# A change to a kernel

A Trainium2 kernel in Tile. Each change is traced through the code before it is run; then its result is given, and at the end why.

## The inputs

From the reference program:

~~~python
D_MODEL = 1024
BATCH = 1
SEQ = 256
DEPTH = 1
PLE_DIM = 256
EPS = 1e-6
SSD_HEADS = 16
SSD_HEAD_DIM = 64
SSD_INNER = SSD_HEADS * SSD_HEAD_DIM
SSD_GROUPS = 2
SSD_STATE = 64
SSD_CONV = 4
SSD_CHUNK = 128
SSD_CONV_CH = SSD_INNER + 2 * SSD_GROUPS * SSD_STATE
ATT_HEADS = 16
ATT_HEAD_DIM = 64
ATT_INNER = ATT_HEADS * ATT_HEAD_DIM
MOBA_BLOCK = 256
MOBA_TOPK = 3
MOBA_QCHUNK = 16
ROPE_THETA = 10000.0
IN_SPLITS = (SSD_INNER, SSD_CONV_CH, SSD_HEADS, ATT_INNER, ATT_INNER, ATT_INNER, D_MODEL, D_MODEL)
IN_WIDTH = 7440
N_GROUPS = 4
EXPERTS_PER_GROUP = 8
TOPK_IN_GROUP = 2
D_EXPERT = 256
kernel_name = "hybrid_ssd_moba_hiermoe_block"
~~~

The reference program's inputs, by name, type and shape:

~~~text
x: float32 [1, 256, 1024]
p: float32 [1, 1, 256, 256]
positions: int32 [1, 256]
attn_norm_w: float32 [1, 1024]
w_in: float32 [1, 1024, 7440]
conv_w: float32 [1, 4, 1280]
conv_b: float32 [1, 1280]
dt_bias: float32 [1, 16]
a_log: float32 [1, 16]
d_skip: float32 [1, 16]
ssd_norm_w: float32 [1, 1024]
w_ssd_out: float32 [1, 1024, 1024]
w_attn_out: float32 [1, 1024, 1024]
w_out: float32 [1, 1024, 1024]
moe_norm_w: float32 [1, 1024]
w_router_group: float32 [1, 1024, 4]
b_router_group: float32 [1, 4]
w_router_expert: float32 [1, 1024, 32]
b_router_expert: float32 [1, 32]
w_exp_gate: float32 [1, 4, 8, 1024, 256]
w_exp_up: float32 [1, 4, 8, 1024, 256]
w_exp_down: float32 [1, 4, 8, 256, 1024]
ple_norm_w: float32 [1, 1024]
w_ple: float32 [1, 256, 1024]
w_ple_gate: float32 [1, 1024, 1024]
final_norm_w: float32 [1024]
~~~

## The kernel

This version passes the check below. Parts that the changes do not touch are left out, as marked.

~~~python
from collections import deque
import numpy as np
import concourse.bass as bass
import concourse.tile as tile
from concourse import mybir
from concourse.bass import ds
F32 = mybir.dt.float32
F32R = mybir.dt.float32r
BF16 = mybir.dt.bfloat16
I32 = mybir.dt.int32
U32 = mybir.dt.uint32
AF = mybir.ActivationFunctionType
OP = mybir.AluOpType
AX = mybir.AxisListType
ET = mybir.EngineType
PSUM = bass.MemoryType.PSUM
DRAM = bass.MemoryType.DRAM
P = 128
D = 1024
S = 256
NT = S // P
NK = D // P
NE = 32
CAP = 32
PREFETCH = {117: 2, 133: 4, 149: 2, 153: 2, 161: 2, 165: 2, 172: 3}
SPLIT_AHEAD = 2
SPLIT_UNTIL = 28
LOAD_AHEAD = 4
LOAD_UNTIL = 24
NPRE = 19
FIRST = 1
NT1 = ((6, 0), (7, 0))
OUT_ACT = 384
EARLY_SPLITS = 4
SPLIT_FIRST = 60
PLE_AT = 84
NRING = 21
NROUND = S // CAP
MAXOV = 16
EPS = 1e-6
NPAGE = 24
NQUART = 4
BIG = -1.0e30
MAGIC = 12582912.0
IN_CHUNKS = (
    [("t0", 2304, 464), ("bc", 2048, 256), ("x0", 1024, 512), ("x1", 1536, 512)]
    + [(f"t{i}", 2304 + 464 + 448 * (i - 1), 448) for i in range(1, 6)]
    + [("t6", 5008, 384)]
    + [("z0", 0, 512), ("z1", 512, 512)]
    + [("gs0", 5392, 512), ("gs1", 5904, 512), ("ga0", 6416, 512), ("ga1", 6928, 512)]
)
def columns(widths):
    at, o = {}, 0
    for n, w in widths:
        at[n] = (o, w)
        o += w
    return at, o
CST, CSTW = columns((("slot1", 32), ("io32", 32), ("gid", 32), ("io16", 16), ("eid", 1), ("r32", 8)))
PAR, PARW = columns((("mnw", 8), ("rnw", 8), ("pnw", 8), ("br", 36)))
EARLY, EARLYW = columns((("triu", 128), ("zero", 128), ("cmask", 128), ("ones", 128), ("invf", 32),
                         ("cw", 40), ("cb", 10), ("snw", 8), ("dskip", 8), ("alog", 16), ("dtb", 16)))
CSAW = EARLY["cw"][0]
def two_over_pi_parts():
    from fractions import Fraction
    two_pi = Fraction("6.28318530717958647692528676655900576839433879875021164194988918461563281257241799725606965")
    r = 1 / two_pi
    parts = []
    e = -2
    for _ in range(6):
        q = Fraction(2) ** (e - 11)
# ... lines 71 to 75 left out
def split_row_blocks(w, cols):
    out = []
    for c0, cw in cols:
        for h in range(2):
            out.append(w[h * 512:(h + 1) * 512, c0:c0 + cw].reshape(4, P, cw).transpose(1, 0, 2).reshape(-1))
    return np.concatenate(out)
def feature_cols(v):
    return v.reshape(-1, P).T
def lay_out(a):
# ... lines 85 to 88 left out
    def put(n, v):
        m, d = (CST, c) if n in CST else (EARLY, ca)
        d[:, m[n][0]:m[n][0] + m[n][1]] = v
# ... lines 92 to 99 left out
    put("eid", i[:, None])
    put("r32", CAP * np.arange(1, 9))
    f = lambda n: np.asarray(a[n])[0]
    every = lambda v: np.broadcast_to(v, (P, len(v)))
    par = np.concatenate([
        f("moe_norm_w").reshape(P, NK),
# ... lines 106 to 118 left out
    return {
# ... lines 120 to 138 left out
        "w_u": f("w_exp_up").reshape(NE, D, 256),
        "w_d": f("w_exp_down").reshape(NE, 256, D),
    }
def build(tc, nc, A, out):
    from contextlib import ExitStack
    with ExitStack() as ctx:
        ctx.enter_context(tc.manual_schedule(engines={ET.SP}))
        emit(ctx, tc, nc, A, out)
def emit(ctx, tc, nc, A, out):
    V, SC, PE, G, SP = nc.vector, nc.scalar, nc.tensor, nc.gpsimd, nc.sync
    kp = ctx.enter_context(tc.tile_pool(name="keep", bufs=1))
    sm = ctx.enter_context(tc.tile_pool(name="small", bufs=2))
    pgp = ctx.enter_context(tc.tile_pool(name="pages", bufs=NPAGE))
    qp = ctx.enter_context(tc.tile_pool(name="quarter", bufs=NQUART))
    psp = ctx.enter_context(tc.tile_pool(name="psum", bufs=1, space=PSUM))
    drp = ctx.enter_context(tc.tile_pool(name="dram", bufs=1, space=DRAM))
    def pg(shape, name, dt=F32):
        return pgp.tile([P] + shape, dt, tag="pg", name=name)
    def qt(shape, name, dt=F32):
        return qp.tile([P] + shape, dt, tag="qt", name=name)
    def acc(name, n=2):
        return [psp.tile([P, 512], F32, tag="acc", name=f"{name}_{i}", bufs=4) for i in range(n)]
    def ps1(shape, name, parts=P, dt=F32):
        return psp.tile([parts] + shape, dt, tag="s", name=name, bufs=2)
    def ps2(shape, name, parts=P, dt=F32):
        return psp.tile([parts] + shape, dt, tag="pt", name=name, bufs=1)
    def ps3(shape, name, parts=P):
        return psp.tile([parts] + shape, F32, tag="o", name=name, bufs=1)
    mm = lambda o, l, r, start, stop: PE.matmul(o, l, r, start=start, stop=stop, skip_group_check=True)
    def mmh(o, l, r, start, stop):
        with tc.high_priority(offset=FIRST):
            mm(o, l, r, start, stop)
    def late(f):
        return lambda *a, **k: tc.keep_in_program_order(f(*a, **k))
    cst = kp.tile([P, CSTW], F32, name="cst")
    par = kp.tile([P, PARW], F32, name="par")
    C = lambda n: cst[:, CST[n][0]:CST[n][0] + CST[n][1]]
    R = lambda n: par[:, PAR[n][0]:PAR[n][0] + PAR[n][1]]
    x_sb = pg([NT, D], "x_sb")
    early = pg([2048], "early")
    E_ = lambda n: early[:, EARLY[n][0]:EARLY[n][0] + EARLY[n][1]]
    eo = [EARLYW]
    def et(shape, parts=P):
        n = int(np.prod(shape))
        a = early[0:parts, eo[0]:eo[0] + n]
        eo[0] += n
        assert eo[0] <= 2048
        if len(shape) == 1:
            return a
        names = "abcd"[:len(shape)]
        return a.rearrange(f"p ({' '.join(names)}) -> p {' '.join(names)}", **dict(zip(names, shape)))
    xn = pg([NT, D], "xn")
    spread = lambda n: bass.AP(tensor=A[n].tensor, offset=A[n].offset, ap=[[0, P], [1, D]])
    ident = kp.tile([P, P], F32, name="ident")
    anb = pg([D], "anb")
    for c in range(2):
        SP.dma_start(x_sb[:, 0, 512 * c:512 * c + 512], A["x"][0:P, 512 * c:512 * c + 512])
    SP.dma_start(ident, A["ident"])
    SP.dma_start(anb, spread("anw"))
    blocks = []
    off = 0
# ... lines 200 to 211 left out
    def w_load(b):
        n, h, src, off, cw = blocks[b]
        t = pg([4, cw], f"wr{b}")
        raws[b] = t
        tf = t.rearrange("p k c -> p (k c)")
        for o, n in ((0, 2 * cw), (2 * cw, 2 * cw)) if b == 0 else ((0, 4 * cw),):
            SP.dma_start(tf[:, o:o + n], bass.AP(tensor=A[src].tensor, offset=A[src].offset + off + o,
                                                 ap=[[4 * cw, P], [1, n]]))
            if b == 0 and o == 0:
                SP.dma_start(x_sb[:, 1, :], A["x"][P:2 * P, :])
    def split(hi, lo, raw, pieces, scales=None):
        n = raw.shape[1]
        if scales is not None:
            for i in range(n):
                sc = scales[:, i:i + 1]
                SC.activation(hi[:, i], raw[:, i], AF.Copy, scale=sc)
                V.scalar_tensor_tensor(lo[:, i], raw[:, i], sc, hi[:, i].bitcast(F32), op0=OP.mult, op1=OP.subtract)
            return
        st = n // pieces
        for i in range(pieces):
            split_rows(hi, lo, raw, slice(i * st, (i + 1) * st))
    def split_rows(hi, lo, raw, s):
        SC.copy(hi[:, s], raw[:, s])
        V.tensor_tensor(lo[:, s], raw[:, s], hi[:, s].bitcast(F32), op=OP.subtract)
    def w_split(b):
        cw = blocks[b][4]
        his[b], los[b] = pg([4, cw], f"wh{b}", F32R), pg([4, cw], f"wl{b}", F32R)
        with tc.high_priority(offset=SPLIT_FIRST if b > 2 else 1):
            split(his[b], los[b], raws.pop(b), 2)
    w_load(0)
    w_load(1)
    pos_i = kp.tile([P, NT], I32, name="pos_i")
    SP.dma_start(pos_i, A["pos"])
    rank_c = kp.tile([P, 2 * P], BF16, name="rank_c")
    SP.dma_start(rank_c, A["rank_c"])
    SP.dma_start(early[:, 0:CSAW], A["csa"])
    SP.dma_start(early[:, CSAW:EARLYW], A["par1"])
    SP.dma_start(cst, A["cst"])
    SP.dma_start(par, A["par"])
    mhalf = kp.tile([P, 4], F32, name="mhalf")
    G.memset(mhalf, -0.5)
    def rms_inv(ss, n, scale, eps, name, E=V):
        v = sm.tile([P, n], F32, name="v" + name, tag="rv")
        r = sm.tile([P, n], F32, name="r" + name, tag="rr")
        E.tensor_scalar(v, ss, scale, eps, op0=OP.mult, op1=OP.add)
        G.tensor_tensor(r, v, mhalf[:, 0:n], op=OP.pow)
        return r
    hT_hi, hT_lo = pg([NK, S], "hT_hi", F32R), pg([NK, S], "hT_lo", F32R)
    inv1 = {}
    def norm_factor(t):
        if t == 0:
            ss = sm.tile([P, 2], F32, name="ss0")
            SC.activation(xn[:, t, 0:512], x_sb[:, t, 0:512], AF.Square, accum_out=ss[:, 0:1])
            V.tensor_tensor_reduce(out=xn[:, t, 512:D], in0=x_sb[:, t, 512:D], in1=x_sb[:, t, 512:D], scale=1.0,
                                   scalar=0.0, op0=OP.mult, op1=OP.add, accum_out=ss[:, 1:2])
            tot = sm.tile([P, 1], F32, name="tot0")
            V.tensor_tensor(tot, ss[:, 0:1], ss[:, 1:2], op=OP.add)
        else:
            for j in range(2):
                s = slice(512 * j, 512 * j + 512)
                G.tensor_tensor(xn[:, t, s], x_sb[:, t, s], anb[:, s], op=OP.mult)
            tot = sm.tile([P, 1], F32, name="tot1")
            SC.activation(pg([D], "sq1"), x_sb[:, t, :], AF.Square, accum_out=tot)
        inv1[t] = rms_inv(tot, 1, 1.0 / D, EPS, f"a{t}")
    def norm_scale(t):
        for j in range(2):
            s = slice(512 * j, 512 * j + 512)
            if t:
                SC.activation(xn[:, t, s], xn[:, t, s], AF.Copy, scale=inv1[t])
            else:
                V.scalar_tensor_tensor(xn[:, t, s], x_sb[:, t, s], inv1[t], anb[:, s], op0=OP.mult, op1=OP.mult)
    def norm_transpose(t, j, between=lambda: None):
        ts_ = slice(t * P, (t + 1) * P)
        pt = ps1([4, P], f"hTp{t}{j}")
        for k4 in range(4):
            k = 4 * j + k4
            PE.transpose(pt[:, k4, :], xn[:, t, k * P:(k + 1) * P], ident)
        between()
        ks = slice(4 * j, 4 * j + 4)
        SC.copy(hT_hi[:, ks, ts_], pt)
        V.tensor_tensor(hT_lo[:, ks, ts_], pt, hT_hi[:, ks, ts_].bitcast(F32), op=OP.subtract)
    start = tc.manual_schedule(engines={ET.PE, ET.Activation, ET.DVE})
    start.__enter__()
    def row_splits(b):
        his[b], los[b] = (pg([4, blocks[b][4]], f"w{i}{b}", F32R) for i in "hl")
        rows = iter(range(4))
        def some_rows():
            i = next(rows)
            split_rows(his[b], los[b], raws[b], slice(i, i + 1))
            if i == 3:
                raws.pop(b)
        return some_rows
# ... lines 304 to 312 left out
    CW = lambda tap, f: cwh[:, tap * 10 + f:tap * 10 + f + 1]
    CB = lambda f: cwh[:, 40 + f:41 + f]
    trig = {}
    def emit_trig():
        W = NT * 32
        work = pg([2048], "trig")
        a12 = work[:, 0:2 * W].rearrange("p (a w) -> p a w", a=2)
        pr = work[:, 2 * W:14 * W].rearrange("p (c w) -> p c w", c=6)
        rd = work[:, 14 * W:26 * W].rearrange("p (c w) -> p c w", c=6)
        ang, fr = (work[:, i * W:(i + 1) * W] for i in (26, 27))
        q, r2 = (work[:, i * W:(i + 2) * W].rearrange("p (a w) -> p a w", a=2) for i in (28, 30))
        posf = sm.tile([P, NT], F32, name="posf", tag="posf")
        late(V.tensor_copy)(posf, pos_i)
# ... lines 326 to 332 left out
        V.tensor_scalar(rd, pr, MAGIC, MAGIC, op0=OP.add, op1=OP.subtract)
        V.tensor_tensor(pr, pr, rd, op=OP.subtract)
# ... lines 335 to 337 left out
        V.tensor_scalar(r2, q, MAGIC, MAGIC, op0=OP.add, op1=OP.subtract)
        V.tensor_tensor(q, q, r2, op=OP.subtract)
        V.tensor_scalar(q, q, 0.4999999, -0.4999999, op0=OP.min, op1=OP.max)
        cs = et([NT, 64])
        sn = et([NT, 64])
        for i, dst in enumerate((cs, sn)):
            SC.activation(dst[:, :, 32:64], q[:, i].rearrange("p (t f) -> p t f", t=NT), AF.Sin, scale=2.0 * np.pi)
        V.tensor_copy(cs[:, :, 0:32], cs[:, :, 32:64])
        V.tensor_scalar(sn[:, :, 0:32], sn[:, :, 32:64], -1.0, None, op0=OP.mult)
        trig["cs"], trig["sn"] = cs, sn
    T = {}
    def fm_chunk(b0, nf, rhs_hi, rhs_lo, name):
        ps = [t.rearrange("p (f s) -> p f s", f=2) for t in acc(name, nf // 2)]
        for h in range(2):
            ensure(b0 + h)
# ... lines 353 to 365 left out
    def tm_chunk(b0, cw, name):
        ps = acc(name)
        order = [(h, t) for h in range(2) for t in range(NT)]
        for h, t in sorted(order, key=lambda a: a[1]) if b0 == 0 else order:
            ensure(b0 + h, 0 if b0 == 0 and t == 0 else None)
            hi, lo = his[b0 + h], los[b0 + h]
# ... lines 372 to 390 left out
    def ensure(b, ahead=None):
        if ahead is None:
            ahead = SPLIT_AHEAD if b < SPLIT_UNTIL else 1
        while splitted[0] <= min(b + ahead, len(blocks) - 1):
            while loaded[0] <= min(splitted[0] + (LOAD_AHEAD if b < LOAD_UNTIL else 1), len(blocks) - 1):
                w_load(loaded[0])
                loaded[0] += 1
            w_split(splitted[0])
            splitted[0] += 1
    def conv_silu(ps, raw, u, f0, nf, name):
        for i in range(nf // 2):
            SC.copy(raw[:, 2 * i:2 * i + 2], ps[i])
        for f in range(nf):
            SC.activation(u[:, f, :], ps[f // 2][:, f % 2, :], AF.Identity, scale=CW(3, f0 + f), bias=CB(f0 + f))
        for f in range(nf):
            for d in (1, 2, 3):
                V.scalar_tensor_tensor(u[:, f, d:S], raw[:, f, 0:S - d], CW(3 - d, f0 + f), u[:, f, d:S],
                                       op0=OP.mult, op1=OP.add)
        SC.activation(raw, u, AF.Tanh)
        V.scalar_tensor_tensor(u, raw, 1.0, u, op0=OP.add, op1=OP.mult)
    def ev_bc():
        ssd_s = pg([4, 512], "ssd_s")
        T["ssd_s"] = ssd_s
        raw = ssd_s[:, 0].rearrange("p (f s) -> p f s", f=2)
        T["bc"] = ssd_s[:, 1].rearrange("p (f s) -> p f s", f=2)
        conv_silu(T.pop("ps_bc"), raw, T["bc"], 8, 2, "bc")
    def ev_x(c):
        if c == 0:
            T["xraw"] = pg([NK, S], "xraw")
            T["xs"] = pg([NK, S], "xsT")
        s = slice(4 * c, 4 * c + 4)
        conv_silu(T.pop(f"ps_x{c}"), T["xraw"][:, s], T["xs"][:, s], 4 * c, 4, f"x{c}")
        if c == 1:
            T.pop("xraw")
    def ev_t(i):
# ... lines 426 to 433 left out
        while a < cw:
# ... lines 435 to 438 left out
            for t in range(NT):
                SC.copy(T[w][:, t, g % D:g % D + n], ps[t][:, a:a + n])
            a += n
            g += n
    def ev_z(c):
        ps = T.pop(f"ps_z{c}")
        if c == 0:
            T["gz"] = pg([NK, S], "gz")
        for i in range(2):
            g = T["gz"][:, 4 * c + 2 * i:4 * c + 2 * i + 2]
            SC.activation(g, ps[i], AF.Tanh, scale=0.5)
            V.scalar_tensor_tensor(g, g, 1.0, ps[i], op0=OP.add, op1=OP.mult)
    def ev_g(n, c):
        ps = T.pop(f"ps_{n}{c}")
        if c == 0:
            T["t" + n] = pg([NK, S], "t" + n)
        for i in range(2):
            SC.activation(T["t" + n][:, 4 * c + 2 * i:4 * c + 2 * i + 2], ps[i], AF.Tanh, scale=0.5)
# ... lines 457 to 462 left out
        SC.activation(u, ab, AF.Exp, scale=-1.0)
        V.tensor_scalar(d, u, 2.0, None, op0=OP.add)
        V.reciprocal(d, d)
        V.tensor_tensor(s, u, d, op=OP.mult)
        V.tensor_tensor(z, s, s, op=OP.mult)
# ... lines 468 to 470 left out
        V.scalar_tensor_tensor(q, q, 2.0, s, op0=OP.add, op1=OP.mult)
# ... lines 472 to 478 left out
    def ssd():
# ... lines 480 to 497 left out
        scr = drp.tile([16, NT, P], F32, name="scr")
        SP.dma_start(scr, acT)
        LT = []
# ... lines 501 to 530 left out
        XC = pg([NT, D], "XC")
# ... lines 532 to 575 left out
    def ssd_norm():
# ... lines 577 to 587 left out
        sc_ = sm.tile([P, 4], F32, name="ssqc", bufs=1)
# ... lines 589 to 600 left out
        for j in range(2):
            s = slice(4 * j, 4 * j + 4)
            SC.copy(hi[:, s], y[:, s])
            V.tensor_tensor(lo[:, s], y[:, s], hi[:, s].bitcast(F32), op=OP.subtract)
        T["yn_hi"], T["yn_lo"] = hi, lo
        yield
    def rope(w):
        src = T.pop(w)
        dst = pg([NK, S], f"rT{w}")
        for t in range(NT):
            xv = src[:, t, :].rearrange("p (h d) -> p h d", d=64)
# ... lines 612 to 621 left out
            for j in range(2):
                pt = ps2([4, P], f"rt{w}{t}{j}")
                for f in range(4):
                    PE.transpose(pt[:, f, :], t1f[:, (4 * j + f) * P:(4 * j + f + 1) * P], ident)
                SC.copy(dst[:, 4 * j:4 * j + 4, t * P:(t + 1) * P], pt)
                yield
        T[f"r{w}"] = dst
    cm0 = E_("cmask")
    cm1 = early[:, EARLY["zero"][0]:EARLY["zero"][0] + 256]
    def attention():
        qT, kT, v = T.pop("r0"), T.pop("r1"), T.pop(2)
        OT_hi, OT_lo = pg([NK, S], "OT_hi", F32R), pg([NK, S], "OT_lo", F32R)
        H = 16
        pexp, ptT, po = {}, {}, {}
        def scores(h):
            f, b = h // 2, slice(64 * (h % 2), 64 * (h % 2) + 64)
            s = ps1([3 * P], f"sc{h}")
            mm(s[:, 0:P], qT[b, f, 0:P], kT[b, f, 0:P], True, True)
            mm(s[:, P:3 * P], qT[b, f, P:S], kT[b, f, :], True, True)
            m = sm.tile([P, 2], F32, name=f"m{h}", tag="m", bufs=3)
            sm_ = qt([3 * P], f"sm{h}")
            V.tensor_tensor_reduce(out=sm_[:, 0:P], in0=s[:, 0:P], in1=cm0, scale=1.0, scalar=-3.0e38, op0=OP.add, op1=OP.max, accum_out=m[:, 0:1])
            V.tensor_tensor_reduce(out=sm_[:, P:], in0=s[:, P:], in1=cm1, scale=1.0, scalar=-3.0e38, op0=OP.add, op1=OP.max, accum_out=m[:, 1:2])
            nm = sm.tile([P, 2], F32, name=f"nm{h}", tag="nm", bufs=3)
            V.tensor_scalar(nm, m, -0.125, None, op0=OP.mult)
            e = qt([3 * P], f"e{h}")
            su = sm.tile([P, 2], F32, name=f"su{h}", tag="su", bufs=3)
            SC.activation(e[:, 0:P], sm_[:, 0:P], AF.Exp, scale=0.125, bias=nm[:, 0:1], accum_out=su[:, 0:1])
# ... lines 650 to 654 left out
        def trans(h):
            e = pexp.pop(h)
            pt = ps2([3, P], f"eT{h}")
            for j in range(3):
                PE.transpose(pt[:, j, :], e[:, j * P:(j + 1) * P], ident)
            t = qt([3, P], f"eTs{h}")
            (SC.copy if h % 2 else V.tensor_copy)(t, pt)
            ptT[h] = t
        def pv(f):
            o = ps3([S], f"o{f}")
            for j in range(2):
                for hh in range(2):
                    h = 2 * f + hh
                    t = ptT[h].rearrange("p a b -> p (a b)")
                    r = (0, S) if j == 0 else (S, 3 * P)
                    mm(o[64 * hh:64 * hh + 64, j * P:S], v[:, j, 64 * h:64 * h + 64], t[:, r[0]:r[1]], j == 0, j == 1)
            for hh in range(2):
                ptT.pop(2 * f + hh)
            SC.copy(OT_hi[:, f, :], o)
            V.tensor_tensor(OT_lo[:, f, :], o, OT_hi[:, f, :].bitcast(F32), op=OP.subtract)
        for h in range(H + 3):
# ... lines 676 to 685 left out
    EW = {}
    nload = [0]
    def expert_load():
# ... lines 689 to 694 left out
        if w == "d":
            t = pg([2, D], f"wd{e}")
            SP.dma_start(t, A["w_d"][e].rearrange("(p c) d -> p c d", c=2))
        else:
            t = pg([NK, 256], f"w{w}{e}")
            SP.dma_start(t, A["w_" + w][e].rearrange("(p k) f -> p k f", k=NK))
        EW[w, e] = t
    PG_ORDER = [(0, 0), (0, 1), (1, 0), (1, 1)]
    pgraw, tail = [], {}
    def ple_load():
        tail["pin"] = qt([NT, 256], "pin")
        SP.dma_start(tail["pin"], A["p"].rearrange("(t p) f -> p t f", p=P))
        tail["wple"] = pg([2, D], "wple")
        SP.dma_start(tail["wple"], A["w_ple"].rearrange("(k p) d -> p k d", p=P))
    def ple_gate_load():
        for kh, c in PG_ORDER:
            raw = pg([4, 512], f"pgr{kh}{c}")
            SP.dma_start(raw.rearrange("p k c -> p (k c)"),
                         bass.AP(tensor=A["w_pg"].tensor, offset=A["w_pg"].offset + (2 * c + kh) * P * 2048,
                                 ap=[[2048, P], [1, 2048]]))
            pgraw.append(raw)
        tail["fnw"] = pg([D], "fnwb")
        SP.dma_start(tail["fnw"], spread("fnw"))
    def prefetch(n):
        for _ in range(n):
            if nload[0] < 3 * NE:
                expert_load()
                if nload[0] == PLE_AT:
                    ple_load()
                if nload[0] == 3 * NE:
                    ple_gate_load()
    sides = deque()
    def step(n=1):
        for _ in range(n):
            while sides:
                try:
                    next(sides[0])
                    break
                except StopIteration:
                    sides.popleft()
    step_no = [0]
    PRE = PREFETCH
    def tick():
        step()
        step_no[0] += 1
        for _ in range(PRE.get(step_no[0], 0)):
            expert_load()
    def run(gen):
        for _ in gen:
            tick()
    b = 0
    T["dtv"] = kp.tile([P, NT, 16], F32, name="dtv")
# ... lines 747 to 791 left out
    for c in range(2):
# ... lines 793 to 796 left out
        for i, ps in enumerate(T.pop(f"ps_ao{c}")):
# ... lines 798 to 800 left out
            d = mT[c][:, :, 2 * i:2 * i + 2]
            SC.copy(d[:, 0], ta[:, s])
            V.tensor_tensor(d[:, 1], ta[:, s], d[:, 0].bitcast(F32), op=OP.subtract)
    for n in ("tga", "tgs", "OT_hi", "OT_lo"):
        T.pop(n)
    wrw = qt([NK, 64], "wrw")
    G.memset(wrw, 0.0)
    SP.dma_start(wrw[:, :, 0:36], A["wr"])
    V.tensor_tensor(wrw[:, :, 0:36], wrw[:, :, 0:36], R("rnw")[:, :, None].to_broadcast([P, NK, 36]), op=OP.mult)
    psos = {(t, 512 * c): a for t in range(NT) for c, a in enumerate(acc(f"pso{t}"))}
    psos[1, 768] = ps1([256], "pso1q")
    def out_proj(h, t, a, n, k4s):
        c = a // 512
        bb = b + 2 * h + c
        cols = slice(a - 512 * c, a - 512 * c + n)
        hi, lo = his[bb], los[bb]
        for k4 in k4s:
            k = 4 * h + k4
            o = psos[t, a][:, 0:n]
            ts_ = slice(t * P, (t + 1) * P)
            mm(o, mT[h][:, 0, k4, ts_], hi[:, k4, cols], k == 0, False)
            mm(o, mT[h][:, 0, k4, ts_], lo[:, k4, cols], False, False)
            mm(o, mT[h][:, 1, k4, ts_], hi[:, k4, cols], False, k == NK - 1)
            if k4 % 2:
                tick()
# ... lines 826 to 833 left out
    lg = kp.tile([P, NT, 40], F32, name="lg")
    G.memset(lg[:, :, 4:8], BIG)
    mk = kp.tile([P, NT, NE], BF16, name="mk")
    comb = kp.tile([P, NT, NE], F32, name="comb")
    rk1 = kp.tile([P, NT, NE], F32, name="rk1")
    fac = kp.tile([P, NT, 2], F32, name="fac")
    nov_i = kp.tile([1, 1], I32, name="nov")
    def tn(shape, name, dt=F32):
        return sm.tile([P] + shape, dt, name=name, tag=name.rstrip("01"), bufs=2)
    half = lambda c: slice(512 * c, 512 * c + 512)
    ssm = [kp.tile([P, 2 + t], F32, name=f"ssm{t}") for t in range(NT)]
    xmT, plg, invm, top = {}, {}, {}, {}
    def x_mid(t, a, n, i):
        s = slice(a, a + n)
        V.scalar_tensor_tensor(x_sb[:, t, s], psos[t, a][:, 0:n], 0.5, x_sb[:, t, s],
                               op0=OP.mult, op1=OP.add)
        SC.activation(qt([n], f"sqm{t}{i}"), x_sb[:, t, s], AF.Square, accum_out=ssm[t][:, i:i + 1])
    def x_parts(t, c, E=V):
        s = half(c)
        SC.copy(xm_hi[:, t, s], x_sb[:, t, s])
        E.tensor_tensor(xm_lo[:, t, s], x_sb[:, t, s], xm_hi[:, t, s].bitcast(F32), op=OP.subtract)
    def x_trans(t, k0, n):
        pt = ps1([n, P], f"xmT{t}{k0}")
        for i in range(n):
            PE.transpose(pt[:, i, :], x_sb[:, t, (k0 + i) * P:(k0 + i + 1) * P], ident)
        xT = qt([n, P], f"xmTs{t}{k0}")
        h = n // 2
        V.tensor_copy(xT[:, 0:h], pt[:, 0:h])
        SC.copy(xT[:, h:n], pt[:, h:n])
        for i in range(n):
            xmT[t, k0 + i] = xT[:, i]
    def x_logits(t, ks):
        if ks[0] == 0:
            plg[t] = (ps2 if t else ps3)([64], f"plg{t}")
        for k in ks:
            mm(plg[t], xmT.pop((t, k)), wrw[:, k, :], k == 0, k == NK - 1)
    def x_inv(t):
        sst = tn([1], f"sst{t}")
        V.tensor_reduce(sst, ssm[t], axis=AX.X, op=OP.add)
        invm[t] = rms_inv(sst, 1, 1.0 / D, EPS, f"m{t}")
    def x_fac(t):
        V.tensor_scalar(fac[:, t, 0:1], invm[t], 0.5, None, op0=OP.mult)
        V.scalar_tensor_tensor(fac[:, t, 1:2], invm[t], 0.5, invm[t], op0=OP.mult, op1=OP.mult)
# ... lines 877 to 900 left out
    def rank(t):
        prk = (ps2 if t else ps3)([NE], f"prk{t}")
        if t:
            mm(prk, onesb, mk[:, 0, :], True, False)
        mm(prk, trisb, mk[:, t, :], t == 0, True)
        V.scalar_tensor_tensor(rk1[:, t, :], prk, 1.0, mk[:, t, :], op0=OP.add, op1=OP.mult)
    def combine(t):
# ... lines 908 to 920 left out
        V.scalar_tensor_tensor(gs, d2, 1.0, gs, op0=OP.add, op1=OP.mult)
        yield
        V.reciprocal(gs, gs)
        V.scalar_tensor_tensor(oh2, oh2, d2, oh1, op0=OP.mult, op1=OP.add)
        yield
        V.tensor_scalar(comb[:, t, :], oh2, gs, None, op0=OP.mult)
    def weave(*gens):
        gens = list(gens)
        while gens:
            for g in list(gens):
                try:
                    next(g)
                except StopIteration:
                    gens.remove(g)
    def count_rounds():
        pc = ps3([NE], "ocount", parts=1)
        for t in range(NT):
            mm(pc, onesb[:, 0:1], mk[:, t, :], t == 0, t == NT - 1)
        more = qt([512], "omore")[0:1, 0:8 * NE].rearrange("p (e r) -> p e r", r=8)
        total = tn([1], "ototal")[0:1]
        V.tensor_tensor(more, pc[:, :, None].to_broadcast([1, NE, 8]),
# ... lines 942 to 946 left out
        yield
    def select(sel, q, t):
        V.tensor_tensor(sel[:, t], rk1[:, t, 4 * q:4 * q + 8, None].to_broadcast([P, 8, CAP]),
                        C("slot1")[:, None, :].to_broadcast([P, 8, CAP]), op=OP.is_equal)
    def new_sel(q):
        return sm.tile([P, NT, 8, CAP], F32R, name=f"sel{q}", tag="sel", bufs=1)
    def gather_mm(pgt, j, t, sel, srcs):
        for k2 in range(2):
            for i, src in enumerate(srcs):
                mm(pgt[:, k2, :], src[:, t, 2 * j + k2::NK], sel, t + k2 + i == 0,
                   t == NT - 1 and i == len(srcs) - 1)
    def gather_out(dst, pgt, j):
        for k2 in range(2):
            k = 2 * j + k2
            if j % 2 == 0:
                SC.activation(dst[:, k, :], pgt[:, k2, :], AF.Copy, scale=R("mnw")[:, k:k + 1])
            else:
                V.tensor_scalar(dst[:, k, :], pgt[:, k2, :], R("mnw")[:, k:k + 1], None, op0=OP.mult)
    def gather_tile(n, name):
        return acc("gat" + name, 1)[0][:, 0:2 * n].rearrange("p (k n) -> p k n", k=2)
    hTg = {}
    middle = tc.manual_schedule(engines={ET.PE, ET.Activation, ET.DVE, ET.Pool})
    middle.__enter__()
    ensure(b + 2), ensure(b + 3)
    out_proj(1, 0, 0, 512, range(4))
    x_mid(0, 0, 512, 0)
    out_proj(1, 0, 512, 512, (0, 1))
    x_trans(0, 0, 4)
    out_proj(1, 0, 512, 512, (2, 3))
    x_mid(0, 512, 512, 1)
    out_proj(1, 1, 0, 512, (0, 1))
    x_trans(0, 4, 4)
    x_inv(0)
    out_proj(1, 1, 0, 512, (2, 3))
    his.pop(b + 2), los.pop(b + 2)
    xm_hi, xm_lo = pg([NT, D], "xm_hi", F32R), pg([NT, D], "xm_lo", F32R)
    x_logits(0, range(8))
    x_mid(1, 0, 512, 0)
    x_parts(0, 0, G), x_parts(0, 1, G), x_parts(1, 0, G)
    weave(choose(0))
    out_proj(1, 1, 512, 256, range(4))
    x_trans(1, 0, 4)
    x_mid(1, 512, 256, 1)
    out_proj(1, 1, 768, 256, (0, 1))
    x_trans(1, 4, 2)
    out_proj(1, 1, 768, 256, (2, 3))
    his.pop(b + 3), los.pop(b + 3)
    mT = None
    y_sb = pg([NT, D], "y_sb")
    x_mid(1, 768, 256, 2)
    x_logits(1, range(6))
    rank(0)
    x_trans(1, 6, 2)
    x_inv(1)
    x_parts(1, 1, G)
    x_logits(1, range(6, 8))
    sel = new_sel(0)
    select(sel, 0, 0)
    flat = lambda t: sel[:, t].rearrange("p e c -> p (e c)")
    weave(choose(1), combine(0))
    pgts = [gather_tile(256, f"0{j}") for j in range(4)]
    for j in range(4):
        gather_mm(pgts[j], j, 0, flat(0), (xm_hi, xm_lo))
    for t in range(NT):
        SC.copy(y_sb[:, t], x_sb[:, t])
    rank(1)
    select(sel, 0, 1)
    hT0 = pg([NK, 256], "hTg0")
    weave(combine(1), count_rounds())
    for j in range(4):
        gather_mm(pgts[j], j, 1, flat(1), (xm_hi, xm_lo))
        gather_out(hT0, pgts[j], j)
    hTg[0], hTg[1] = (hT0, sel), (hT0, sel)
    prefetch(NPRE - nload[0])
    middle.__exit__(None, None, None)
    pgts = psos = xm_hi = xm_lo = wrw = None
    def gather(dst, rhs_of, n, name):
        for j in range(4):
            pgt = gather_tile(n, f"{name}{j}")
            for t in range(NT):
                gather_mm(pgt, j, t, rhs_of(t), (x_sb,))
            gather_out(dst, pgt, j)
    def factors(sel, n, name):
        pf = ps3([2], "pf" + name, parts=n)
        for t in range(NT):
            mm(pf, sel(t), fac[:, t, :], t == 0, t == NT - 1)
        f = sm.tile([P, 2], F32, name="f" + name, tag="f", bufs=2)
        V.tensor_copy(f[0:n], pf)
        return f
    def hidden(pgu, f, n, name):
        hq = qt([512], "hq" + name)
        hd = hq[:, 0:256]
        SC.activation(hd[0:n], pgu[:, 0:256], AF.Tanh, scale=f[0:n, 0:1])
        V.scalar_tensor_tensor(hd[0:n], hd[0:n], 1.0, pgu[:, 0:256], op0=OP.add, op1=OP.mult)
        V.scalar_tensor_tensor(hd[0:n], hd[0:n], f[0:n, 1:2], pgu[:, 256:512], op0=OP.mult, op1=OP.mult)
        pt = ps2([2, n], "hdT" + name)
        for c in range(2):
            PE.transpose(pt[:, c, :], hd[0:n, c::2], ident[0:n, 0:n])
        hT = hq[:, 256:512].rearrange("p (c n) -> p c n", c=2)
        SC.copy(hT[:, :, 0:n], pt)
        return hT
    def weights_T(sq, n, name):
        pw = ps2([NT, P], "swT" + name, parts=n)
        for t in range(NT):
            PE.transpose(pw[:, t, :], sq[:, t * n:(t + 1) * n], ident)
        sw = sq[:, 256:512].rearrange("p (t n) -> p t n", t=NT)
        SC.copy(sw[0:n], pw)
        return sw
    def scatter(sw, y, n, name):
        for t in range(NT):
            for c, po in enumerate(acc(f"sca{name}{t}")):
                s = slice(512 * c, 512 * c + 512)
                mm(po, sw[0:n, t, :], y[c][0:n], True, True)
                V.tensor_tensor(y_sb[:, t, s], y_sb[:, t, s], po, op=OP.add)
    def gather_pair(q):
        g, sel = pg([NK, 256], f"hTg{q}"), new_sel(q)
        for t in range(NT):
            select(sel, q, t)
        gather(g, lambda t: sel[:, t].rearrange("p e c -> p (e c)").bitcast(F32), 256, str(q))
        hTg[q], hTg[q + 1] = (g, sel), (g, sel)
    def quad(q):
        if q in (2, 4, 6):
            gather_pair(q)
        g, sel = hTg.pop(q)
        sel = sel[:, :, 4 * (q % 2):4 * (q % 2) + 4, :]
        o0 = P * (q % 2)
        es = range(4 * q, 4 * q + 4)
        pgu = ps1([512], f"gu{q}")
        for i, w in enumerate("gu"):
            for k in range(NK):
                for j, e in enumerate(es):
                    mm(pgu[32 * j:32 * j + 32, 256 * i:256 * i + 256], g[:, k, o0 + 32 * j:o0 + 32 * j + 32],
                       EW[w, e][:, k, :], k == 0, k == NK - 1)
            for e in es:
                EW.pop((w, e))
            prefetch(4)
        sq = qt([512], f"selw{q}")
        for t in range(NT):
            V.tensor_tensor(sq[:, t * P:(t + 1) * P].rearrange("p (e c) -> p e c", e=4), sel[:, t].bitcast(F32),
                            comb[:, t, 4 * q:4 * q + 4, None].to_broadcast([P, 4, CAP]), op=OP.mult)
        sw = weights_T(sq, P, str(q))
        f = factors(lambda t: sel[:, t].rearrange("p e c -> p (e c)").bitcast(F32), P, str(q))
        hT = hidden(pgu, f, P, str(q))
        py = acc(f"py{q}")
        for js in ((0, 1, 2, 3),) if q < 7 else ((0, 1, 2), (3,)):
            for c in range(2):
                for n in range(2):
                    for j in js:
                        mm(py[n][32 * j:32 * j + 32, :], hT[:, c, 32 * j:32 * j + 32],
                           EW["d", 4 * q + j][:, c, 512 * n:512 * n + 512], c == 0, c == 1)
        for e in es:
            EW.pop(("d", e))
        prefetch(4)
        if q == 7:
            return sw, py
        y = [qt([512], f"ye{q}{c}") for c in range(2)]
        for c in range(2):
            (V.tensor_copy if c else SC.copy)(y[c], py[c])
        scatter(sw, y, P, str(q))
    def overflow_rounds():
        nov = nc.values_load(nov_i, min_val=0, max_val=MAXOV - 1,
                             skip_runtime_bounds_check_because="512 choices fill at most 15 rounds beyond the first")
        with tc.For_i(0, nov, 1) as it:
            work = pg([2048], "owk")
            pc = ps2([1], "ocnt", parts=NE)
            for t in range(NT):
                mm(pc, mk[:, t, :], onesb[:, 0:1], t == 0, t == NT - 1)
            ind = work[0:NE, 0:8]
            cnt = tn([1], "ocn")[0:NE]
            V.tensor_copy(cnt, pc)
            V.tensor_scalar(ind, C("r32")[0:NE], cnt, None, op0=OP.is_lt)
            ext, extb = tn([1], "oext")[0:NE], tn([1], "oexb", BF16)[0:NE]
            V.tensor_reduce(ext, ind, axis=AX.X, op=OP.add)
            V.tensor_copy(extb, ext)
            pb = ps2([1], "obase", parts=NE)
            mm(pb, trisb[0:NE, 0:NE], extb, True, True)
            base = tn([1], "obs")[0:NE]
            V.tensor_copy(base, pb)
            posr = work[0:NE, 8:16]
            V.tensor_scalar(posr, C("io16")[0:NE, 0:8], base, None, op0=OP.add)
            oh = work[0:NE, 128:128 + 8 * MAXOV].rearrange("p (r i) -> p r i", r=8)
            V.tensor_tensor(oh, C("io16")[0:NE, None, :].to_broadcast([NE, 8, MAXOV]),
                            posr[:, :, None].to_broadcast([NE, 8, MAXOV]), op=OP.is_equal)
            V.tensor_tensor(oh, oh, ind[:, :, None].to_broadcast([NE, 8, MAXOV]), op=OP.mult)
            rhs, rhsb = work[0:NE, 16:16 + 2 * MAXOV], work[0:NE, 1824:1840].bitcast(BF16)
            V.tensor_reduce(rhs[:, 0:MAXOV], oh.rearrange("p r i -> p i r"), axis=AX.X, op=OP.add)
            V.tensor_scalar(rhs[:, 0:MAXOV], rhs[:, 0:MAXOV], C("eid")[0:NE], None, op0=OP.mult)
            V.tensor_tensor(oh, oh, C("r32")[0:NE, :, None].to_broadcast([NE, 8, MAXOV]), op=OP.mult)
            V.tensor_reduce(rhs[:, MAXOV:2 * MAXOV], oh.rearrange("p r i -> p i r"), axis=AX.X, op=OP.add)
            V.tensor_copy(rhsb, rhs)
            pl = ps2([2 * MAXOV], "olist")
            mm(pl, onesb[0:NE, :], rhsb, True, True)
            lst = work[:, 64:64 + 2 * MAXOV]
            V.tensor_copy(lst, pl)
            lsi = work[0:1, 1792:1824].bitcast(I32)
            V.tensor_copy(lsi, pl[0:1, :])
            e = nc.values_load(lsi[0:1, ds(it, 1)], engines=[ET.SP, ET.DVE], min_val=0, max_val=NE - 1,
                               skip_runtime_bounds_check_because="an index of an expert")
            ow = pg([2048], "ow")
            wgu, wd = ow.rearrange("p (k f) -> p k f", k=NK), ow.rearrange("p (c d) -> p c d", c=2)
            cur = sm.tile([P, NT, 2], F32, name="ocur", bufs=1)
            off = sm.tile([P, 1], F32, name="ooff", bufs=1)
            V.tensor_copy(off, lst[:, ds(it + MAXOV, 1)])
            V.tensor_copy(cur[:, :, 0:1], rk1[:, :, ds(e, 1)])
            V.tensor_copy(cur[:, :, 1:2], comb[:, :, ds(e, 1)])
            so = work[:, 512:512 + NT * CAP].rearrange("p (t c) -> p t c", t=NT)
            sow = work[:, 1024:1536]
            slots = work[:, 96:96 + CAP]
            V.tensor_scalar(slots, C("slot1"), off, None, op0=OP.add)
            for t in range(NT):
                V.tensor_scalar(so[:, t], slots, cur[:, t, 0:1], None, op0=OP.is_equal)
                V.tensor_scalar(sow[:, t * CAP:(t + 1) * CAP], so[:, t], cur[:, t, 1:2], None, op0=OP.mult)
            g = work[:, 1536:1536 + NK * CAP].rearrange("p (k c) -> p k c", k=NK)
            gather(g, lambda t: so[:, t], CAP, "o")
            pgu = ps1([512], "guo", parts=CAP)
            for i, w in enumerate(("w_g", "w_u")):
                SP.dma_start(wgu, A[w][ds(e, 1)].rearrange("a (p k) f -> p (a k) f", k=NK))
                for k in range(NK):
                    mm(pgu[:, 256 * i:256 * i + 256], g[:, k, :], wgu[:, k, :], k == 0, k == NK - 1)
            SP.dma_start(wd, A["w_d"][ds(e, 1)].rearrange("a (p c) d -> p (a c) d", c=2))
            sw = weights_T(sow, CAP, "o")
            f = factors(lambda t: so[:, t], CAP, "o")
            hT = hidden(pgu, f, CAP, "o")
            y = [qt([512], f"yo{c}") for c in range(2)]
            for n in range(2):
                s = slice(512 * n, 512 * n + 512)
                py = ps1([512], f"pyo{n}", parts=CAP)
                for c in range(2):
                    mm(py, hT[:, c, 0:CAP], wd[:, c, s], c == 0, c == 1)
                SC.copy(y[n][0:CAP], py)
            scatter(sw, y, CAP, "o")
    overflow_rounds()
    prefetch(NRING - nload[0])
    for q in range(7):
        quad(q)
    pin, wple = tail["pin"], tail.pop("wple")
    ppt = ps2([2, S], "ppT")
    for k in range(2):
        for t in range(NT):
            PE.transpose(ppt[:, k, t * P:(t + 1) * P], pin[:, t, k * P:(k + 1) * P], ident)
    pT = qt([2, S], "pT")
    SC.copy(pT, ppt)
    pe_ = pg([NT, D], "pemb")
    for t in range(NT):
        for c in range(2):
            s = slice(512 * c, 512 * c + 512)
            pp = ps3([512], f"pp{t}{c}")
            for k in range(2):
                mm(pp, pT[:, k, t * P:(t + 1) * P], wple[:, k, s], k == 0, k == 1)
            SC.activation(pe_[:, t, s], pp, AF.Copy, scale=0.5)
    wple = None
    sw, py = quad(7)
    end = tc.manual_schedule(engines={ET.PE, ET.Activation, ET.DVE, ET.Pool})
    end.__enter__()
    half = lambda c: slice(512 * c, 512 * c + 512)
    y = [qt([512], f"ye7{c}") for c in range(2)]
    SC.copy(y[0], py[0])
    V.tensor_copy(y[1], py[1])
    po = {}
    def scatter7(t, c):
        po[t, c] = acc(f"sca7{t}{c}", 1)[0]
        mm(po[t, c], sw[:, t, :], y[c], True, True)
    def add7(t, c):
        V.tensor_tensor(y_sb[:, t, half(c)], y_sb[:, t, half(c)], po.pop((t, c)), op=OP.add)
    x3_hi, x3_lo = pg([NK, S], "x3_hi", F32R), pg([NK, S], "x3_lo", F32R)
    def x3_T(t, j):
        pt = ps1([4, P], f"x3T{t}{j}")
        for k4 in range(4):
            k = 4 * j + k4
            PE.transpose(pt[:, k4, :], y_sb[:, t, k * P:(k + 1) * P], ident)
        d = (slice(None), slice(4 * j, 4 * j + 4), slice(t * P, (t + 1) * P))
        return d, pt
    def x3_out(d, pt):
        SC.copy(x3_hi[d], pt)
        V.tensor_tensor(x3_lo[d], pt, x3_hi[d].bitcast(F32), op=OP.subtract)
    gw = {}
    def gate_hi(kh, c, rows):
        if (kh, c) not in gw:
            gw[kh, c] = [pg([4, 512], f"pg{i}{kh}{c}", F32R) for i in "hl"]
        raw = pgraw[PG_ORDER.index((kh, c))]
        for i in rows:
            SC.activation(gw[kh, c][0][:, i], raw[:, i], AF.Copy, scale=R("pnw")[:, 4 * kh + i:4 * kh + i + 1])
    def gate_lo(kh, c, rows):
        hi, lo = gw[kh, c]
        raw = pgraw[PG_ORDER.index((kh, c))]
        for i in rows:
            sc = R("pnw")[:, 4 * kh + i:4 * kh + i + 1]
            V.scalar_tensor_tensor(lo[:, i], raw[:, i], sc, hi[:, i].bitcast(F32), op0=OP.mult, op1=OP.subtract)
    def gate_rows(kh, c, rows):
        gate_hi(kh, c, rows)
        gate_lo(kh, c, rows)
    pgate = {}
    def ple_gate(t, a, n, kh, passes=((0, 1, 2),)):
        if (t, a) not in pgate:
            pgate[t, a] = acc(f"pgate{t}{a}", 1)[0] if a < 768 else ps3([512], "pgateq")
        o = pgate[t, a][:, 0:n]
        ts_, s = slice(t * P, (t + 1) * P), slice(a % 512, a % 512 + n)
        hi, lo = gw[kh, a // 512]
        for ps in passes:
            for k4 in range(4):
                k = 4 * kh + k4
                for p in ps:
                    mm(o, (x3_lo if p == 1 else x3_hi)[:, k, ts_], (lo if p == 2 else hi)[:, k4, s],
                       k == p == 0, k == NK - 1 and p == 2)
    inv3 = {}
    def inverse3(t):
        ss = tn([1], f"ss3{t}")
        SC.activation(junk[:, t], y_sb[:, t, :], AF.Square, accum_out=ss)
        inv = rms_inv(ss, 1, 1.0 / D, EPS, f"p{t}")
        inv3[t] = tn([1], f"hinv{t}")
        V.tensor_scalar(inv3[t], inv, 0.5, None, op0=OP.mult)
    fnw = tail["fnw"]
    fin, ssf, fac3 = {}, {}, {}
    def gated(t, a, n):
        if t not in fin:
            fin[t], ssf[t] = pg([2, D], f"fin{t}"), []
        SC.activation(fin[t][:, 0, a:a + n], pgate[t, a][:, 0:n], AF.Tanh, scale=inv3[t])
    def add_gated(t, a, n, between=lambda: None):
        s = slice(a, a + n)
        th = fin[t][:, 0, s]
        V.scalar_tensor_tensor(th, th, 1.0, pe_[:, t, s], op0=OP.add, op1=OP.mult)
        between()
        V.tensor_tensor(y_sb[:, t, s], y_sb[:, t, s], th, op=OP.add)
    def squares(t, a, n):
        s = slice(a, a + n)
        ssf[t].append(tn([1], f"ssf{t}{a}"))
        SC.activation(fin[t][:, 0, s], y_sb[:, t, s], AF.Square, accum_out=ssf[t][-1])
    def mean_square(t, i):
        u = tn([1], f"vf{t}{i}")
        V.tensor_scalar(u, ssf[t][i], 1.0 / D, fac3[t] if i else EPS, op0=OP.mult, op1=OP.add)
        fac3[t] = u
    def out_factor(t):
        r = tn([1], f"rf{t}")
        G.tensor_tensor(r, fac3[t], mhalf[:, 0:1], op=OP.pow)
        return r
    def times_fnw(t, a, n, E):
        s = slice(a, a + n)
        E.tensor_tensor(fin[t][:, 1, s], y_sb[:, t, s], fnw[:, s], op=OP.mult)
    def put_out(t, inv):
        for s in (slice(0, OUT_ACT), slice(OUT_ACT, D)):
            o = fin[t][:, 0, s]
            if s.start:
                V.tensor_scalar(o, fin[t][:, 1, s], inv, None, op0=OP.mult)
            else:
                SC.activation(o, fin[t][:, 1, s], AF.Copy, scale=inv)
            SP.dma_start(out[t * P:(t + 1) * P, s], o)
    scatter7(0, 0), scatter7(1, 0), scatter7(0, 1)
    add7(0, 0), add7(1, 0)
# ... lines 1295 to 1330 left out
    ple_gate(1, 512, 256, 1)
    add_gated(1, 0, 512, between=lambda: mean_square(0, 1))
    inv = out_factor(0)
    times_fnw(1, 0, 512, G)
# ... lines 1335 to 1342 left out
    put_out(0, inv)
    add_gated(1, 768, 256, between=lambda: mean_square(1, 1))
    squares(1, 768, 256)
    times_fnw(1, 768, 256, V)
# ... lines 1347 to 1349 left out
def kernel(**inputs):
    import concourse.bacc as bacc
    from concourse.bass_utils import run_bass_kernel_spmd
    nc = bacc.Bacc("TRN2", target_bir_lowering=False, num_devices=1)
    arrays = lay_out(inputs)
    aps = {n: nc.dram_tensor("in_" + n, v.shape, mybir.dt.from_np(v.dtype), kind="ExternalInput").ap()
           for n, v in arrays.items()}
    out = nc.dram_tensor("out", (S, D), F32, kind="ExternalOutput").ap()
    with tile.TileContext(nc, schedule_with_timeline_sim=True) as tc:
        build(tc, nc, aps, out)
    r = run_bass_kernel_spmd(nc, [{"in_" + n: np.ascontiguousarray(v) for n, v in arrays.items()}], core_ids=[0])
    return r.results[0]["out"].reshape(1, S, D)
~~~

## The check

Each version is built for the chip and then run in the instruction-level simulator with its race detector on. The run must end, and the outputs must be finite and agree with the reference within bounds. A version can fail by a data race, a semaphore race, a deadlock, NaN or inf, wrong values, a read of memory that it has not written, or a refusal by the build. The simulator fills memory that was never written with NaN and refuses most reads of bytes that still belong to an earlier tile. Tile gives a tile its slot at its first write; tiles of one tag take their slots in the order in which the code first writes them, while other ready work may be reordered; a deadlock over slots is found when the kernel is built. The race detector takes semaphore waits and drains, with what follows from them, as order. Queue order serves between TensorE's matmuls and transposes, except in the row-tile case below; on another engine it does not order a compute instruction's write after an earlier compute instruction's read, whatever the distance. It also counts as data races, when nothing orders them, two engines on one PSUM bank and 32-partition quadrant, reads included; two matmuls from different row tiles of one tiling mode into one bank and quadrant; and two Pool instructions in which different Q7 cores both read or both write the same 16 partitions, the cores being counted from each operand's start partition. A wait on an engine's compute instruction covers its earlier compute instructions. Most reads of SBUF or PSUM bytes last written under another tensor's name are refused, padding included.

## Change 1, to the kernel above

~~~diff
--- before.py
+++ after.py
@@ -27,14 +27,14 @@
 SPLIT_UNTIL = 28
 LOAD_AHEAD = 4
 LOAD_UNTIL = 24
-NPRE = 19
+NPRE = 20
 FIRST = 1
 NT1 = ((6, 0), (7, 0))
 OUT_ACT = 384
 EARLY_SPLITS = 4
 SPLIT_FIRST = 60
 PLE_AT = 84
-NRING = 21
+NRING = 20
 NROUND = S // CAP
 MAXOV = 16
 EPS = 1e-6
@@ -992,7 +992,6 @@
     out_proj(1, 1, 768, 256, (2, 3))
     his.pop(b + 3), los.pop(b + 3)
     mT = None
-    y_sb = pg([NT, D], "y_sb")
     x_mid(1, 768, 256, 2)
     x_logits(1, range(6))
     rank(0)
@@ -1007,8 +1006,6 @@
     pgts = [gather_tile(256, f"0{j}") for j in range(4)]
     for j in range(4):
         gather_mm(pgts[j], j, 0, flat(0), (xm_hi, xm_lo))
-    for t in range(NT):
-        SC.copy(y_sb[:, t], x_sb[:, t])
     rank(1)
     select(sel, 0, 1)
     hT0 = pg([NK, 256], "hTg0")
@@ -1019,12 +1016,13 @@
     hTg[0], hTg[1] = (hT0, sel), (hT0, sel)
     prefetch(NPRE - nload[0])
     middle.__exit__(None, None, None)
-    pgts = psos = xm_hi = xm_lo = wrw = None
-    def gather(dst, rhs_of, n, name):
+    pgts = psos = wrw = None
+    y_sb = x_sb
+    def gather(dst, rhs_of, n, name, srcs):
         for j in range(4):
             pgt = gather_tile(n, f"{name}{j}")
             for t in range(NT):
-                gather_mm(pgt, j, t, rhs_of(t), (x_sb,))
+                gather_mm(pgt, j, t, rhs_of(t), srcs)
             gather_out(dst, pgt, j)
     def factors(sel, n, name):
         pf = ps3([2], "pf" + name, parts=n)
@@ -1062,7 +1060,7 @@
         g, sel = pg([NK, 256], f"hTg{q}"), new_sel(q)
         for t in range(NT):
             select(sel, q, t)
-        gather(g, lambda t: sel[:, t].rearrange("p e c -> p (e c)").bitcast(F32), 256, str(q))
+        gather(g, lambda t: sel[:, t].rearrange("p e c -> p (e c)"), 256, str(q), (xm_hi, xm_lo))
         hTg[q], hTg[q + 1] = (g, sel), (g, sel)
     def quad(q):
         if q in (2, 4, 6):
@@ -1157,7 +1155,7 @@
                 V.tensor_scalar(so[:, t], slots, cur[:, t, 0:1], None, op0=OP.is_equal)
                 V.tensor_scalar(sow[:, t * CAP:(t + 1) * CAP], so[:, t], cur[:, t, 1:2], None, op0=OP.mult)
             g = work[:, 1536:1536 + NK * CAP].rearrange("p (k c) -> p k c", k=NK)
-            gather(g, lambda t: so[:, t], CAP, "o")
+            gather(g, lambda t: so[:, t], CAP, "o", (xm_hi.bitcast(F32), xm_lo.bitcast(F32)))
             pgu = ps1([512], "guo", parts=CAP)
             for i, w in enumerate(("w_g", "w_u")):
                 SP.dma_start(wgu, A[w][ds(e, 1)].rearrange("a (p k) f -> p (a k) f", k=NK))
~~~

### Trace

1. The diff, in order:
   - `NPRE` goes from 19 to 20: expert pages (tag `pg`) requested by the end of the `middle` section.
   - `NRING` goes from 21 to 20: expert pages requested after the overflow loop.
   - `y_sb = pg([NT, D], "y_sb")` is removed: one `pg` page fewer.
   - The two `SC.copy(y_sb[:, t], x_sb[:, t])` are removed from ScalarE.
   - `xm_hi`, `xm_lo` are no longer set to None, and `y_sb = x_sb` makes the sum accumulate in the x tile.
   - `gather` takes `srcs`.
   - `gather_pair` uses F32R `sel` with `(xm_hi, xm_lo)`.
   - The loop's gather uses `so` with bitcast F32 views of both.

2. Aliasing: who still needs the old x when the sum is added in place? Before, `gather` read `x_sb` for q = 2, 4, 6, after `scatter` had changed `y_sb`. Now every gather reads `xm_hi`, `xm_lo`. These are written by `x_parts(0, 0, G), x_parts(0, 1, G), x_parts(1, 0, G)` and `x_parts(1, 1, G)`, which cover t = 0, 1 and both halves. `x_trans(1, 6, 2)` and the squares in `x_mid` read `x_sb` before any scatter, and Tile tracks these accesses on one tile. `scatter` reads and writes `y_sb[:, t, s]`, now bytes of `x_sb` written by `x_mid` at columns 0..511, 512..767 and 768..1023 for t = 1, and both halves for t = 0. Every byte is written, under its own tile. The aliasing closes.

3. Removed copies: did they order anything needed? They only filled `y_sb`. With the alias, the first `V.tensor_tensor(y_sb[:, t, s], y_sb[:, t, s], po, op=OP.add)` depends on `x_mid`'s write and on `x_parts`' reads on ScalarE and Pool, through the same tile `x_sb`. Tile emits those waits. Nothing is lost.

4. Operands and accumulation of the new gather. In `gather_mm` with two sources the start flag is `t + k2 + i == 0`, true only at t = 0, k2 = 0, i = 0. The stop flag is at t = 1, i = 1. For one `pgt` of [P, 2, 256], 2 KiB, one bank, the first start clears the bits of the whole bank, so k2 = 1 finds clear bits and overwrites. The Trainium skill's PSUM page gives that behaviour: a matmul without the first flag overwrites where the bit is clear. Later trips add. The sum of hi and lo is x, as `xm_lo` is `x_sb` minus `xm_hi`.
   - Dtypes: in `gather_pair`, `src` is F32R and `sel` F32R, the pairing of the `middle` gather with `flat(t)`.
   - In the loop, `so` is a slice of the F32 page `work`, and the sources are bitcast to F32, so both sides are 4-byte F32. `src[:, t, 2 * j + k2::NK]` gives 128 columns from 1024. The shapes hold.

5. Slots of tag `pg`: `NPAGE = 24` pages. Each page here is 2048 fp32 = 8 KiB. The count at the end of `middle` in the passing code is `x_sb`, `xm_hi`, `xm_lo`, `y_sb`, `hT0` = 5, plus 19 expert pages = 24. It fits exactly. The out-projection weights were popped and `mT` is None. After the change: `x_sb`, `xm_hi`, `xm_lo`, `hT0` = 4, plus 20 = 24. This point also fits exactly.
   - The printed ticks give 2 + 4 + 2 + 2 + 2 + 2 + 3 = 17 loads at most, and `prefetch(NPRE - nload[0])` tops up to 20. Each load is one `pg` page, as `t = pg([2, D], f"wd{e}")` and `t = pg([NK, 256], f"w{w}{e}")` show. The left-out lines of `expert_load` only precede these allocations.

6. Next `pg` writers: the overflow loop. Inside `tc.For_i(0, nov, 1)` stand `work = pg([2048], "owk")`, first written by `V.tensor_scalar(ind, C("r32")[0:NE], cnt, ...)`, and `ow = pg([2048], "ow")`, first written by the `SP.dma_start(wgu, ...)`. Both are live together: `work` holds `g`, `so` and `sow` while `ow` holds the weights.
   - Passing code: `xm_hi` and `xm_lo` had their last reader in the second gather of `middle`, so the residents were `x_sb`, `y_sb`, `hT0` and 19 expert pages = 22. Adding `work` and `ow` gives 24.
   - Changed code: the residents are `x_sb`, `xm_hi`, `xm_lo`, `hT0` and 20 expert pages = 24. Adding `work` and `ow` gives 26.

7. Can any of the 24 be released before `work` gets its slot?
   - `x_sb` is read and written by the loop's `scatter` and up to the end.
   - `xm_hi` and `xm_lo` are read by the loop's `gather(g, lambda t: so[:, t], CAP, "o", ...)` and by `gather_pair(2)`, `(4)`, `(6)`.
   - `hT0` is read by `quad(0)` and `quad(1)`, after the loop.
   - The 20 expert pages are experts whose first readers are in `quad(0)` and later; the loop loads its own weights into `ow` and does not touch `EW`.

   So no release comes before the loop body.

8. Could the scheduler avoid this by holding back the last expert loads, or by running `quad(0)` first? Tiles of one tag are first written in code order, so expert pages 18, 19 and 20 precede `work`. SP is under `manual_schedule`, which also keeps its loads in order. `quad(0)` stands after a runtime loop whose body is a separate block, so its matmuls cannot release pages ahead of it. The actual trip count `nov` does not matter either, because the body is built whatever its value.

9. `NRING` for completeness: `prefetch(NRING - nload[0])` is now `prefetch(0)`. After the loop, 4 + 20 = 24 is consistent, just as 3 + 21 = 24 was before. The new constants balance the count at the end of `middle` and after the loop, but not inside it: two pages too many are held there.

10. Weighing: the in-place sum, the accumulation flags and the dtypes close. The slot count does not. `work` waits for a page whose release depends on instructions behind the loop, or on the loop's own later readers, on every schedule. It is found while the kernel is built, before any data runs. The forecast is a deadlock over slots.

Verdict before the run: it deadlocks (chance of passing: 5 in 100).

### Result

The version deadlocked.

~~~text
DeadlockException: Deadlock detected!
Tile sel2_3781 (needed by I-3782, InstTensorTensor from kernel.py::949) is waiting for a slot of tag 'sel' of pool 'small' (bufs=1); all of that tag's slots are held by sel0_3217.
Tile owk_3349 (needed by I-3337, BassTileLoopBlock from kernel.py::1107) is waiting for a slot of tag 'pg' of pool 'pages' (bufs=24); all of that tag's slots are held by hTg0_3275, wd0_2827, wd1_2829, wd2_2954, wd3_2956, wg0_2201, wg1_2203, wg2_2515, wg3_2517, wg4_2990, wg5_2992, wg6_3053, wg7_3055, wu0_2519, wu1_2521, wu2_2756, wu3_2758, wu4_3057, wu5_3323, wu6_3325, wu7_3327, x_sb_76, xm_hi_3111, xm_lo_3112.
If the tiles on a line above must be live at the same time, raise bufs= for their tag or give some of them another tag.
  line 1356, in kernel: with tile.TileContext(nc, schedule_with_timeline_sim=True) as tc:
~~~

## Trying a fix

Steps 6 and 7 found it: `owk_3349` waits behind 24 holders, among them `xm_hi_3111`, `xm_lo_3112` and 20 expert pages. The loop needs two pages, so `NPRE` must be 18. The same excess threatens `hTg6`: 3 + 20 + `wple` leaves no page; `PLE_AT` must come later.

~~~diff
--- before.py
+++ after.py
@@ -28,5 +28,5 @@
 LOAD_AHEAD = 4
 LOAD_UNTIL = 24
-NPRE = 20
+NPRE = 18
 FIRST = 1
 NT1 = ((6, 0), (7, 0))
@@ -34,5 +34,5 @@
 EARLY_SPLITS = 4
 SPLIT_FIRST = 60
-PLE_AT = 84
+PLE_AT = 93
 NRING = 20
 NROUND = S // CAP
~~~

Four residents, 18 expert pages, `work` and `ow` make 24. `prefetch(NRING - nload[0])` then adds two loads in the loop's freed pages. At each `gather_pair` the count is 3 + 20 + 1 = 24, since `ple_load` now falls in `quad(6)`, after `hTg6`. The printed ticks load 17, below 18. Remaining risks are the later `pin` among four `qt` slots and a value or race fault that the deadlock hid. Chance of passing: 85 in 100.

The patched version passed the check.

The pass confirms that 18 expert pages leave `work` and `ow` their two slots; not run on a chip. The patch cures the fault by giving up the raised `NPRE`: 18 is one below the 19 of the kernel before the change, and two of the 20 loads move behind the loop. "`NPRE` must be 18" should say at most 18. `PLE_AT = 93` is not proven: the claimed threat to `hTg6` counts 25, but the kernel before the change also counts 2 + 21 + `wple` + `hTg6` = 25 and passed.

## Why change 1 failed

Tiles of one tag share `bufs` slots, and when all of that tag's slots are held a tile waits until a holder's last use is over. None of the holders can leave first, since each still has a reader in the loop or in work held behind it.

In the kernel before the change `xm_hi` and `xm_lo` died with the `middle` gather. The residents at the loop were then 22, and both loop pages fitted.

On a chip. The build stops while the instructions are being ordered, so no program exists and nothing reaches a chip.

The trace in hindsight. The forecast was right. Steps 6 and 7 decided it, and the message's holders confirm their list.

The recount gives 17 loads from ticks, 22 residents at the loop before the change and 24 after it. Step 8's ground, "its matmuls cannot release pages ahead of it" because the loop body is "a separate block", was a guess about the builder: the message shows `sel2`, from after the loop, already waiting on a slot. Likely `quad(0)` is held by tag order instead, since the loop's `guo` comes before `gu0` in tag `s`.

The failing build left the values of steps 2 to 4 untested. The patched version keeps the in-place sum and the new gather operands and passed, which supports them on the check's data; whether the loop body ran there is not shown.

To carry over. When a change keeps tiles alive into a runtime loop, or raises a prefetch count ahead of it, count the tag's live tiles inside the loop body too, adding the pages the body itself claims, and not only before and after it.
